# A change to a kernel

A Trainium2 kernel in Tile. Each change is traced through the code before it is run; then its result is given, and at the end why.

## The inputs

From the reference program:

~~~python
D_MODEL = 1024
BATCH = 1
SEQ = 1024
DEPTH = 2
CONV_WIDTH = D_MODEL // 2
CONV_HEADS = 8
CONV_K = 3
POOL_WIDTH = D_MODEL // 2
POOL_WINDOWS = (2, 4, 8, 16)
POOL_GROUPS = len(POOL_WINDOWS)
POOL_GROUP_DIM = POOL_WIDTH // POOL_GROUPS
MIX_WIDTH = CONV_WIDTH + POOL_WIDTH
IN_COLS = 4 * CONV_WIDTH + 2 * POOL_WIDTH
NORM_EPS = 1e-6
DEPTH_2 = 1
CHUNK = 64
Q_BLOCK = 128
GMLP_BLOCK = 128
A_GROUPS = 4
A_GDIM = 64
A_WIDTH = A_GROUPS * A_GDIM
B_HEADS = 4
B_QK_DIM = 64
B_V_DIM = 2 * B_QK_DIM
B_WIDTH = B_HEADS * B_V_DIM
C_HEADS = 4
C_HEAD_DIM = 64
C_WIDTH = C_HEADS * C_HEAD_DIM
IDX_HEADS = 8
IDX_DIM = 32
TOPK_MAX = 256
MIX_WIDTH_2 = A_WIDTH + B_WIDTH + C_WIDTH
FFN_HIDDEN = -(-8 * D_MODEL // (3 * 256)) * 256
OFF_A_U = 0
OFF_A_V = OFF_A_U + A_WIDTH
OFF_B_Q = OFF_A_V + A_WIDTH
OFF_B_K = OFF_B_Q + B_HEADS * 2 * B_QK_DIM
OFF_B_V = OFF_B_K + B_HEADS * 2 * B_QK_DIM
OFF_C_Q = OFF_B_V + B_WIDTH
OFF_C_K = OFF_C_Q + C_WIDTH
OFF_C_V = OFF_C_K + C_WIDTH
def setup_inputs(seed=0):
    out = dict(first_inputs(seed))
    for name, value in second_inputs(seed + 1).items():
        if name != "x":
            out[name + "_2"] = value
    return out
def setup_inputs(seed=0):
    import zlib
    import numpy as np
    out = dict(_drawn_inputs(seed))
    spreads = {}
    factors = {'gmlp_b_s_2': 3.404,
     'gmlp_ln_g_2': 7.49,
     'gmlp_ln_b_2': 37.571,
     'lam_q1_2': 4.993,
     'lam_k1_2': 3.666,
     'lam_k2_2': 3.278,
     'diff_subln_g_2': 5.303,
     'ln1_b_2': 2.675,
     'ln2_b_2': 2.84}
    for name, (base, spread) in spreads.items():
        noise = np.random.default_rng([zlib.crc32(name.encode()), seed]).standard_normal(out[name].shape)
        drawn = base * np.exp(spread * noise) if base else spread * noise
        out[name] = jnp.asarray(drawn.astype(out[name].dtype))
    for name, factor in factors.items():
        out[name] = (out[name] * factor).astype(out[name].dtype)
    return out
~~~

## The kernel

This version passes the check below. Parts that the changes do not touch are left out, as marked.

~~~python
import math
from collections import deque
from contextlib import ExitStack
import concourse.bass as bass
import concourse.tile as tile
from concourse import mybir
from concourse._compat import with_exitstack
F32 = mybir.dt.float32
F32R = mybir.dt.float32r
BF = mybir.dt.bfloat16
I32 = mybir.dt.int32
AF = mybir.ActivationFunctionType
OP = mybir.AluOpType
PSUM = bass.MemoryType.PSUM
DRAM = bass.MemoryType.DRAM
D = 1024
T = 1024
NT = 8
NSLOT = 41
FFN = 2816
NF = FFN // 128
ALPHA = 2.0 ** 0.25
GELU_C = math.sqrt(2.0 / math.pi)
NEG = -1.0e30
SLOPES = [2.0 ** (-8.0 * (h + 1) / 4) for h in range(4)]
WINDOWS = (2, 4, 8, 16)
BATCHES = ((0, 1), (2,), (3,), (4,), (5,), (6,), (7,))
B_Q, B_K, B_V, C_Q, C_K, C_V, I_Q = 512, 1024, 1536, 2048, 2304, 2560, 2816
I_TAIL = 2984
I_K_ROW, I_W_ROW = 88, 120
class WeightStream:
    def __init__(self, net):
        self.net = net
        self.src = []
        self.raw, self.parts = {}, {}
        self.n_dma = self.n_split = 0
        self.load_ahead, self.split_ahead = 3, 1
    def add(self, src):
        self.src.append(src)
        return len(self.src) - 1
    def _load(self, i):
        src = self.src[i]
        a, b = src.shape[1], src.shape[2]
        raw = self.net.rawp.tile([128, 1024], F32, name="wraw")[:, :a * b].rearrange("p (a b) -> p a b", a=a)
        self.net.nc.sync.dma_start(raw, src)
        self.raw[i] = raw
    def _split(self, i):
        net, raw = self.net, self.raw.pop(i)
        a, b = raw.shape[1], raw.shape[2]
        hi = net.slot("whi", F32R)[:, :a * b].rearrange("p (a b) -> p a b", a=a)
        lo = net.slot("wlo", F32R)[:, :a * b].rearrange("p (a b) -> p a b", a=a)
        net.nc.scalar.activation(hi, raw, AF.Copy)
        net.lo_engine().tensor_tensor(lo, raw, hi.bitcast(F32), op=OP.subtract)
        self.parts[i] = (hi, lo)
    def ahead(self, i, loads, splits):
        last = len(self.src) - 1
        while self.n_split <= min(i + splits, last):
            while self.n_dma <= min(max(i + loads, self.n_split), last):
                self._load(self.n_dma)
                self.n_dma += 1
            self._split(self.n_split)
            self.n_split += 1
        while self.n_dma <= min(i + loads, last):
            self._load(self.n_dma)
            self.n_dma += 1
    def get(self, i):
        self.ahead(i, self.load_ahead, self.split_ahead)
        return self.parts[i]
    def drop(self, i):
        self.parts.pop(i, None)
class Net:
    def __init__(self, ctx, tc, io, out, stop):
        self.tc, self.nc, self.io, self.out, self.stop = tc, tc.nc, io, out, stop
        self.consts = ctx.enter_context(tc.tile_pool(name="consts", bufs=1))
        self.small = ctx.enter_context(tc.tile_pool(name="small", bufs=6))
        self.dram = ctx.enter_context(tc.tile_pool(name="dram", bufs=1, space=DRAM))
        self.slots = ctx.enter_context(tc.tile_pool(name="slots", bufs=NSLOT))
        self.rawp = ctx.enter_context(tc.tile_pool(name="rawp", bufs=3))
        self.ps = self.extra = None
# ... lines 80 to 83 left out
        self.ws = WeightStream(self)
    def slot(self, name, dt=F32):
        return self.slots.tile([128, 1024], dt, name=name, tag="s")
    def xslot(self, name, dt=F32):
        return self.extra.tile([128, 1024], dt, name=name, tag="x")
    def sm(self, name, n, dt=F32, bufs=None):
        return self.small.tile([128, n], dt, name=name, bufs=bufs)
    def bank2(self):
        return self.ps.tile([128, 1024], F32, name="acc", tag="a", bufs=3)
    def bank1(self):
        return self.ps.tile([128, 512], F32, name="tp", tag="t", bufs=2)
    def lo_engine(self):
        return self.nc.vector if self.lo_dve else self.nc.gpsimd
    def mm(self, out, lhsT, rhs, start, stop):
        self.nc.tensor.matmul(out, lhsT=lhsT, rhs=rhs, start=start, stop=stop)
        if not self.in_bg:
            self.ticks += 1
            while self.bg and self.ticks >= self.bg[0][0]:
                self.ticks -= self.bg[0][0]
                self.run_one()
            if not self.bg:
                self.ticks = 0
    def run_one(self):
        fn = self.bg.popleft()[1]
        self.in_bg = True
        fn()
        self.in_bg = False
    def later(self, cost, fn, *a):
        self.bg.append((cost, lambda: fn(*a)))
    def drain(self):
        while self.bg:
            self.run_one()
        self.ticks = 0
    def mm3(self, out, w, x, first, last):
        self.mm(out, w[0], x[0], first, False)
        self.mm(out, w[0], x[1], False, False)
        self.mm(out, w[1], x[0], False, last)
    def rsqrt(self, dst, src, scale, eps):
        n = src.shape[-1]
        t = self.sm("rs_t", 8)[:, :n]
        self.nc.vector.tensor_scalar(t, src, scale, eps, op0=OP.mult, op1=OP.add)
        self.nc.gpsimd.tensor_tensor(dst, t, self.mhalf[:, :n], op=OP.pow)
    def split_psum(self, hi, lo, ps, scale=None):
        self.nc.scalar.activation(hi, ps, AF.Copy)
        self.nc.vector.tensor_tensor(lo, ps, hi.bitcast(F32), op=OP.subtract)
    def split_sbuf(self, hi, lo, src):
        self.nc.scalar.activation(hi, src, AF.Copy)
        self.lo_engine().tensor_tensor(lo, src, hi.bitcast(F32), op=OP.subtract)
    def rows_bcast(self, row, n):
        return bass.AP(tensor=row.tensor, offset=row.offset, ap=[[0, 128], [1, n]])
    def hslot(self, name):
        return {}
    def piece(self, store, kp, th, name):
        if (kp, th) not in store:
            store[kp, th] = tuple(self.slot(name + s, F32R).rearrange("p (a b) -> p a b", a=2)
                                  for s in ("h", "l"))
        return store[kp, th]
    def part(self, store, k, th):
        hi, lo = store[k // 2, th]
        return hi[:, k % 2, :], lo[:, k % 2, :]
    def setup(self):
        nc, io, C = self.nc, self.io, self.consts
        self.mhalf = C.tile([128, 8], F32, name="mhalf")
        nc.gpsimd.memset(self.mhalf, -0.5)
        ones = C.tile([128, 128], F32, name="ones")
        nc.gpsimd.memset(ones, 1.0)
        self.ones = ones
        self.ident = C.tile([128, 128], F32, name="ident")
        nc.gpsimd.affine_select(self.ident, ones, pattern=[[1, 128]], compare_op=OP.is_equal, fill=0.0,
                                base=0, channel_multiplier=-1)
        self.junk = C.tile([128, 1024], BF, name="junk")
        prow = C.tile([128, 128], F32, name="prow")
        nc.gpsimd.memset(prow, 0.0)
        def rows(r, ap, n):
            nc.sync.dma_start(prow[r:r + n, :], bass.AP(tensor=ap.tensor, offset=ap.offset,
                                                        ap=[[128, n], [1, 128]]))
        rows(68, io["c"], 8)
        rows(0, io["g_pre"], 16)
        self.xt = []
        for tt in range(8):
            self.xt.append(self.slot("xr"))
            nc.sync.dma_start(self.xt[-1], io["x"][0, tt * 128:(tt + 1) * 128, :])
            if tt == 1:
                rows(16, io["w_conv"], 24)
                rows(40, io["pool_scale"], 8)
                rows(48, io["ln1_g_2"], 8)
                rows(56, io["ln1_b_2"], 8)
                rows(64, io["gmlp_b_s_2"], 4)
        pt = self.bank2()[:, :128]
        nc.tensor.transpose(pt, prow, self.ident)
        self.col = C.tile([128, 128], F32, name="col")
        nc.vector.tensor_copy(self.col, pt)
        c = self.col[:, 68:76]
        th = C.tile([128, 8], F32, name="c_th")
        self.c_act = C.tile([128, 8], F32, name="c_act")
        nc.scalar.activation(th, c, AF.Tanh, scale=0.5)
        nc.vector.tensor_scalar(th, th, 1.0, 0.5, op0=OP.add, op1=OP.mult)
        nc.vector.tensor_mul(self.c_act, th, c)
        self.hps = C.tile([128, 8], F32, name="hps")
        nc.vector.tensor_scalar(self.hps, self.col[:, 40:48], 0.5, None, op0=OP.mult)
        self.inv = C.tile([128, 16], F32, name="inv")
        nc.gpsimd.iota(self.inv, pattern=[[1, 16]], base=1, channel_multiplier=0,
                       allow_small_or_imprecise_dtypes=True)
        nc.vector.reciprocal(self.inv, self.inv)
        self.g1s = [C.tile([128, 8], F32, name=f"g1s{l}") for l in range(2)]
        self.shift = [C.tile([128, 8], F32, name=f"shift{l}") for l in range(2)]
        self.gg = [None, None]
    def ada_begin(self, L, s):
        acc = self.slot("ada")
        self.nc.gpsimd.memset(acc, 0.0)
        self.nc.sync.dma_start(acc[0:1, :], self.io["b_ada"][L:L + 1, s * D:(s + 1) * D])
        return acc
    def ada_cols(self, L, acc, s, k0, ks):
        nc = self.nc
        p = self.bank1()
        for j in range(ks):
            nc.tensor.matmul(p[:, j:j + 1], lhsT=acc[:, (k0 + j) * 128:(k0 + j + 1) * 128], rhs=self.ones[:, :1],
                             start=True, stop=True)
        c = slice(k0, k0 + ks)
        if s == 0:
            nc.vector.tensor_copy(self.shift[L][:, c], p[:, :ks])
        else:
            nc.vector.scalar_tensor_tensor(self.g1s[L][:, c], p[:, :ks], 1.0, self.col[:, 8 * L + k0:8 * L + k0 + ks],
                                           op0=OP.add, op1=OP.mult)
    def ada_gate(self, L, acc):
        nc = self.nc
        for c in range(2):
            c = slice(c * 512, (c + 1) * 512)
            p = self.bank1()
            nc.tensor.matmul(p, lhsT=self.ones, rhs=acc[:, c], start=True, stop=True)
            nc.vector.tensor_tensor(self.gg[L][:, c], p, self.gg[L][:, c], op=OP.mult)
    def ada_later(self, L, sections, cost):
        todo = [(s, k) for s in sections for k in range(8)]
        raws, accs = {}, {}
        def load(s, k):
            raws[s, k] = self.slot("adaw")
            self.nc.sync.dma_start(raws[s, k], self.io["w_ada"][L, k * 128:(k + 1) * 128, s * D:(s + 1) * D])
            if k == 0:
                accs[s] = self.ada_begin(L, s)
            if k == 7 and s == 2:
                self.gg[L] = self.slot("gg")
                self.nc.sync.dma_start(self.gg[L], self.rows_bcast(self.io["g_post"][L:L + 1, :], D))
        def step(n):
            if n + 2 < len(todo):
                load(*todo[n + 2])
            if n < len(todo):
                s, k = todo[n]
                self.nc.vector.scalar_tensor_tensor(accs[s], raws.pop((s, k)), self.c_act[:, k:k + 1], accs[s],
                                                    op0=OP.mult, op1=OP.add)
            if n >= 2 and todo[n - 2][1] == 7:
                s = todo[n - 2][0]
                if s < 2:
                    self.ada_cols(L, accs.pop(s), s, 0, 8)
                else:
                    self.ada_gate(L, accs.pop(s))
        for n in range(2):
            self.later(cost, load, *todo[n])
        for n in range(len(todo) + 2):
            self.later(cost, step, n)
    def rms(self, x, name):
        ss = self.sm(name, 2)
        self.nc.scalar.activation(self.junk, x, AF.Square, accum_out=ss[:, 0:1])
        self.rsqrt(ss[:, 1:2], ss[:, 0:1], 1.0 / D, 1e-6)
        return ss[:, 1:2]
    def transpose_piece(self, store, kp, th, toks, scale, bias, name):
        nc = self.nc
        hi, lo = self.piece(store, kp, th, name)
        h = None if scale is None else (self.xslot if self.extra else self.slot)("tsc").rearrange("p (a b) -> p a b", a=2)
        for j in range(2):
            k = 2 * kp + j
            ps = self.bank1()
            for t in range(4):
                nc.tensor.transpose(ps[:, t * 128:(t + 1) * 128], toks[4 * th + t][:, k * 128:(k + 1) * 128], self.ident)
            if h is None:
                self.split_psum(hi[:, j, :], lo[:, j, :], ps)
            else:
                nc.scalar.activation(h[:, j, :], ps, AF.Identity, scale=scale[:, k:k + 1], bias=bias[:, k:k + 1])
        if h is not None:
            nc.vector.tensor_copy(hi, h)
            nc.vector.tensor_tensor(lo, h, hi.bitcast(F32), op=OP.subtract)
    def ftile(self, ps, w, H, th, first=True):
        hi, lo = w
        out = ps[:, th * 512:(th + 1) * 512]
        for k in range(8):
            self.mm3(out, (hi[:, k, :], lo[:, k, :]), self.part(H, k, th), k == 0, k == 7)
    def first_ftiles(self, ids, H):
        ws, ps = self.ws, [self.bank2() for _ in ids]
        for th in range(2):
            for n, i in enumerate(ids):
                self.ftile(ps[n], ws.get(i), H, th)
            if th == 0:
                self.drain()
        for i in ids:
            ws.drop(i)
        return ps
    def whole_ftile(self, i, H):
        ps = self.bank2()
        w = self.ws.get(i)
        for th in range(2):
            self.ftile(ps, w, H, th)
        self.ws.drop(i)
        return ps
    def token_batch(self, ids, order, Y, tts, cols=1024):
        pss = [self.bank2() for _ in tts]
        for n, k in enumerate(order):
# ... lines 289 to 300 left out
        ws, io = self.ws, self.io
        self.plan1 = []
        for L in range(2):
# ... lines 304 to 342 left out
            def add_down(gi=len(self.plan3) - 1, f0=f, nf=nf):
                self.plan3[gi][3] = [ws.add(io["w_down_2"][0][128 * j:128 * j + 128, :]
                                            .rearrange("(a p) f -> p a f", a=1)) for j in range(f0, f0 + nf)]
# ... lines 346 to 348 left out
    def silu2(self, ps, name, slot=None):
        nc = self.nc
        th = (slot or self.slot)(name + "t")
        nc.scalar.activation(th, ps, AF.Tanh, scale=0.5)
        nc.vector.scalar_tensor_tensor(th, th, 1.0, ps, op0=OP.add, op1=OP.mult)
        return th
    def put_y(self, Y, k, y):
        for th in range(2):
            hi, lo = self.piece(Y, k // 2, th, "y")
            s = y[:, th * 512:(th + 1) * 512]
            self.split_sbuf(hi[:, k % 2, :], lo[:, k % 2, :], s)
    def block1(self, L, H):
        nc = self.nc
        wp, ids, korder, wo = self.plan1[L]
        Y = {}
        st = {}
        pend = []
        def evac(kind, j, ps):
            if kind == "up":
                w = WINDOWS[j]
                p = self.pads.tile([128, 1040], F32, name="pp")
                nc.gpsimd.memset(p[:, :16], 0.0)
                nc.scalar.activation(p[:, 16:], ps, AF.Copy)
                s, step = p, 1
                while step < w:
                    n = self.pads.tile([128, 1040], F32, name="pw", bufs=2)
                    a = 2 * step - 1
                    nc.vector.tensor_tensor(n[:, a:], s[:, a:], s[:, a - step:1040 - step], op=OP.add)
                    s, step = n, 2 * step
                m = self.slot("pooled")
                nc.vector.scalar_tensor_tensor(m, s[:, 16:], 1.0 / w, p[:, 16:], op0=OP.mult, op1=OP.subtract)
                e = self.sm("edge", 16)
                nc.vector.tensor_tensor(e[:, :w], s[:, 16:16 + w], self.inv[:, :w], op=OP.mult)
                nc.vector.tensor_tensor(m[:, :w], e[:, :w], p[:, 16:16 + w], op=OP.subtract)
                hi, lo = self.slot("pmh", F32R), self.slot("pml", F32R)
                self.split_sbuf(hi, lo, m)
                st["m", j] = (hi, lo)
            elif kind == "gp":
                st["s", j] = self.silu2(ps, "gp")
                pend.append(lambda: mix(j))
            elif kind == "u":
                u = self.slot("u")
                nc.scalar.activation(u, ps, AF.Copy)
                st["u"] = u
            elif kind == "c":
                z = self.pads.tile([128, 1026], F32, name="z", bufs=1)
                nc.gpsimd.memset(z[:, :2], 0.0)
                nc.vector.tensor_tensor(z[:, 2:], ps, st["u"], op=OP.mult)
                a = self.slot("cv")
                col = [self.col[:, 16 + (L * 3 + t) * 4 + j:17 + (L * 3 + t) * 4 + j] for t in range(3)]
                nc.vector.tensor_scalar(a, z[:, 2:], col[2], None, op0=OP.mult)
                nc.vector.scalar_tensor_tensor(a, z[:, 1:1025], col[1], a, op0=OP.mult, op1=OP.add)
                nc.vector.scalar_tensor_tensor(a, z[:, 0:1024], col[0], a, op0=OP.mult, op1=OP.add)
                st["a"] = a
            elif kind == "g":
                s2 = self.silu2(ps, "ga")
                a = st["a"]
                nc.vector.scalar_tensor_tensor(a, a, 0.5, s2, op0=OP.mult, op1=OP.mult)
            else:
                y = self.slot("y")
                nc.vector.tensor_tensor(y, ps, st["a"], op=OP.mult)
                self.put_y(Y, j, y)
        def mix(g):
            hi, lo = st["m", g]
            wh, wl = self.ws.get(wp)
            ps = self.bank2()
            for th in range(2):
                s = slice(th * 512, (th + 1) * 512)
                self.mm3(ps[:, s], (wh[:, g, :], wl[:, g, :]), (hi[:, s], lo[:, s]), True, True)
            y = self.slot("y")
            nc.vector.scalar_tensor_tensor(y, ps, self.hps[:, 4 * L + g:4 * L + g + 1], st["s", g],
                                           op0=OP.mult, op1=OP.mult)
            self.put_y(Y, 4 + g, y)
        self.ws.get(wp)
        first = ids[:3]
        pss = self.ready if L == 0 else self.first_ftiles([i for _, _, i in first], H)
        self.ready = None
        self.ws.ahead(ids[3][2], 2, 1)
        for (kind, j, _), ps in zip(first, pss):
            evac(kind, j, ps)
        if L == 0:
            self.ada_later(0, (2,), 12)
        self.ada_later(1, (0, 1, 2), 30) if L == 0 else None
        for kind, j, i in ids[3:]:
            ps = self.whole_ftile(i, H)
            if pend:
                pend.pop(0)()
            evac(kind, j, ps)
        H.clear()
        self.drain()
        def ysl(k, tt):
            hi, lo = self.part(Y, k, tt // 4)
            s = slice((tt % 4) * 128, (tt % 4) * 128 + 128)
            return hi[:, s], lo[:, s]
        last = L == 1
        xs, xn, Hn = {}, {}, {}
        src = self.io["x"][0] if L == 0 else self.xd[0]
        dst = self.dram.tile([T, D], F32, name=f"xd{L}")
        self.xd = getattr(self, "xd", []) + [dst]
        def loadx(tt):
            if tt < 8:
                xs[tt] = self.slot("xr")
                nc.sync.dma_start(xs[tt], src[tt * 128:(tt + 1) * 128, :])
        for tt in range(3):
            loadx(tt)
        sc = (None, None) if last else (self.g1s[1], self.shift[1])
        toks = xs if last else xn
        for tts in BATCHES:
            if tts[0] == 7:
                self.ws.ahead(wo[-1], 3, 3)
            if tts[0] == 5:
                for kp in range(4):
                    self.later(24, self.transpose_piece, Hn, kp, 0, toks, sc[0], sc[1], "h")
            if tts[0] == 4:
                for kp in range(4):
                    Y.pop((kp, 0))
            pss = self.token_batch(wo, korder, ysl, tts)
            loadx(tts[-1] + 2)
            pair = list(zip(pss, tts))
            sss = [self.rms(ps, "po_ss") for ps, _ in pair]
            for (ps, tt), ss in zip(pair, sss):
                t = self.slot("pt")
                nc.vector.scalar_tensor_tensor(t, ps, ss, self.gg[L], op0=OP.mult, op1=OP.mult)
                nc.vector.tensor_tensor(xs[tt], xs[tt], t, op=OP.add)
            for _, tt in pair:
                nc.sync.dma_start(dst[tt * 128:(tt + 1) * 128, :], xs[tt])
            if not last:
                sss = [self.rms(xs[tt], "pn_ss") for _, tt in pair]
                for (_, tt), ss in zip(pair, sss):
                    xn[tt] = self.slot("xn")
                    nc.vector.tensor_scalar(xn[tt], xs[tt], ss, None, op0=OP.mult)
        for i in wo:
            self.ws.drop(i)
        self.gg[L] = None
        self.drain()
        for n, kp in enumerate(range(4)):
            self.later(40 if n == 0 else 8, self.transpose_piece, Hn, kp, 1, toks, sc[0], sc[1], "h")
        return Hn
    def start(self):
        nc = self.nc
        xn = {}
        ids = [i for _, _, i in self.plan1[0][1][:3]]
        H = {}
        acc = {s: self.slot("ada") for s in (1, 0)}
        for s in (1, 0):
            nc.gpsimd.memset(acc[s], 0.0)
            nc.sync.dma_start(acc[s][0:1, :], self.io["b_ada"][0:1, s * D:(s + 1) * D])
        w = self.io["w_ada"][0].rearrange("(k p) f -> p k f", p=128)
        raws = {}
        def load(kp):
            for s in (1, 0):
                for k0 in (0, 4):
                    raw = raws[kp, s, k0] = self.slot("adaw").rearrange("p (k f) -> p k f", k=4)
                    c0 = s * D + kp * 256
                    nc.sync.dma_start(raw, w[:, k0:k0 + 4, c0:c0 + 256])
        def sums(kp):
            for s in (1, 0):
                a = acc[s][:, kp * 256:(kp + 1) * 256]
                for k in range(8):
                    nc.vector.scalar_tensor_tensor(a, raws[kp, s, k - k % 4][:, k % 4, :],
                                                   self.c_act[:, k:k + 1], a, op0=OP.mult, op1=OP.add)
        load(0)
        self.ws.ahead(ids[-1], 0, -9)
        for t0 in (0, 4):
            xs = self.xt[t0:t0 + 4]
            sss = [self.rms(x, "pn_ss") for x in xs]
            for n, (x, ss) in enumerate(zip(xs, sss)):
                xn[t0 + n] = self.slot("xn")
                nc.vector.tensor_scalar(xn[t0 + n], x, ss, None, op0=OP.mult)
        self.xt = None
        sums(0)
        self.ws.ahead(ids[-1], 0, 0)
        load(1)
        pss = [self.bank2() for _ in ids]
        for kp in range(4):
            for s in (1, 0):
                self.ada_cols(0, acc[s], s, 2 * kp, 2)
            if kp < 2:
                load(kp + 2)
            for th in range(2):
                self.transpose_piece(H, kp, th, xn, self.g1s[0], self.shift[0], "h")
            if kp < 3:
                sums(kp + 1)
            for th in range(2):
                for i, ps in zip(ids, pss):
                    hi, lo = self.ws.parts[i]
                    for j in range(2):
                        k = 2 * kp + j
                        self.mm3(ps[:, th * 512:(th + 1) * 512], (hi[:, k, :], lo[:, k, :]), self.part(H, k, th),
                                 k == 0, k == 7)
        for i in ids:
            self.ws.drop(i)
        self.ready = pss
        return H
    def rep_rows(self, dst, src, row, n):
        for r in range(128 // n):
            self.nc.sync.dma_start(dst[r * n:(r + 1) * n, :], src[row:row + n, :])
    def attention_consts(self):
        nc, io = self.nc, self.io
        self.dist = self.slot("dist")
        nc.gpsimd.iota(self.dist, pattern=[[1, 1024]], base=-896, channel_multiplier=-1,
                       allow_small_or_imprecise_dtypes=True)
        nc.scalar.activation(self.dist, self.dist, AF.Abs)
        nc.gpsimd.tensor_scalar(self.dist, self.dist, -1.0, None, op0=OP.mult)
        nc.gpsimd.memset(self.dist[:64, 960:], NEG)
        self.cqs = self.consts.tile([128, 2], F32, name="cqs")
        for h in range(4):
            nc.gpsimd.memset(self.cqs[64 * (h % 2):64 * (h % 2) + 64, h // 2:h // 2 + 1], 0.125 / SLOPES[h])
        lam = self.xslot("lam")[:, :256].rearrange("p (a b) -> p a b", a=4)
        for n, name in enumerate(("lam_q1_2", "lam_k1_2", "lam_q2_2", "lam_k2_2")):
            nc.sync.dma_start(lam[:, n, :], self.rows_bcast(io[name], 64))
        e = self.consts.tile([128, 4], F32, name="lam_e")
        for n in range(2):
# ... lines 562 to 564 left out
        lam_init = 0.8 - 0.6 * math.exp(0.0)
        nc.vector.tensor_tensor(e[:, 2:3], e[:, 1:2], e[:, 0:1], op=OP.subtract)
        nc.vector.tensor_scalar(e[:, 3:4], e[:, 2:3], -lam_init, None, op0=OP.add)
        self.neg_lam = e[:, 3:4]
        self.subg = self.consts.tile([128, 128], F32, name="subg")
        nc.sync.dma_start(self.subg, self.rows_bcast(io["diff_subln_g_2"], 128))
        nc.vector.tensor_scalar(self.subg, self.subg, 1.0 - lam_init, None, op0=OP.mult)
    def gmlp_consts(self):
        nc, io = self.nc, self.io
        raw = self.slot("gws")[:, :512].rearrange("p (g s) -> p g s", g=4)
        nc.sync.dma_start(raw, io["gmlp_w_s_2"][0].rearrange("g t s -> t g s"))
        gc = self.slot("gconst")
        self.wsT = gc[:, :512].rearrange("p (g s) -> p g s", g=4)
        self.alg, self.alb = gc[:, 512:768], gc[:, 768:]
        ps = self.bank2()[:, :512].rearrange("p (g s) -> p g s", g=4)
        for g in range(4):
            nc.tensor.transpose(ps[:, g, :], raw[:, g, :], self.ident)
        nc.vector.tensor_scalar(self.wsT, ps, 0.5, None, op0=OP.mult)
        nc.gpsimd.memset(self.wsT[64:, :, :64], 0.0)
        self.bs = self.consts.tile([128, 4], F32, name="bs")
        nc.vector.tensor_scalar(self.bs, self.col[:, 64:68], 0.5, None, op0=OP.mult)
        nc.sync.dma_start(self.alg, self.rows_bcast(io["gmlp_ln_g_2"], 256))
        nc.sync.dma_start(self.alb, self.rows_bcast(io["gmlp_ln_b_2"], 256))
    def keep(self, ps, name, scale=1.0):
        t = self.xslot("pj")
        self.nc.scalar.activation(t, ps, AF.Copy, scale=scale)
        d = self.dram.tile([128, T], F32, name=name)
        self.nc.sync.dma_start(d, t)
        return d, t
    def indexer(self, pss):
# ... lines 595 to 597 left out
        self.iw = self.consts.tile([128, 8, 8], F32, name="iw")
        ps = self.bank2().rearrange("p (a b) -> p a b", a=8)
        for tt in range(8):
            nc.tensor.transpose(ps[:, tt, :], tail_sb[:, tt * 128:(tt + 1) * 128], self.ident)
        nc.vector.tensor_scalar(self.iw, ps[:, :, I_W_ROW:I_W_ROW + 8], 8 ** -0.5 * 32 ** -0.5, None, op0=OP.mult)
        st = {}
        def stack_load(key, src, row):
            st[key] = self.slot("ist")
            self.rep_rows(st[key], src, row, 32)
        def stack_split(key):
            raw = st.pop(key)
            s = self.slot("iss", F32R)
            nc.scalar.activation(s, raw, AF.Copy)
            for a, b in ((64, 128),) if key != "k" else ((32, 64), (96, 128)):
                nc.vector.tensor_tensor(s[a:b, :], raw[a:b, :], s[a:b, :].bitcast(F32), op=OP.subtract)
            st["s", key] = s
# ... lines 614 to 643 left out
    VT, AT = (6, 5, 3), (7, 4, 2)
    def select_begin(self):
        nc, C = self.nc, self.consts
        f = lambda name, dt=F32: C.tile([128, 6], dt, name=name)
# ... lines 648 to 658 left out
    def cs(self, i):
        return slice(self.kc[i], self.kc[i] + 1)
    def count(self, i, op, value, out):
        g = self.slot("ct")[:, :128 * (i + 1)]
        self.nc.vector.tensor_scalar(g, self.score[i], value, None, op0=op, op1=OP.add, accum_out=out)
        return g
    def select_sign(self, i):
        self.count(i, OP.is_ge, 0.0, self.k_cnt[:, self.cs(i)])
    def select_sign_all(self):
        nc = self.nc
        nc.vector.tensor_scalar(self.k_t, self.k_cnt, 256.0, None, op0=OP.is_ge)
        nc.vector.tensor_scalar(self.k_sig, self.k_t, 2.0, -1.0, op0=OP.mult, op1=OP.add)
        nc.vector.tensor_scalar(self.k_m, self.k_need, -1.0, 256.0, op0=OP.mult, op1=OP.add)
        nc.vector.tensor_tensor(self.k_m, self.k_m, self.k_t, op=OP.mult)
        nc.vector.tensor_tensor(self.k_need, self.k_need, self.k_m, op=OP.add)
        nc.vector.tensor_copy(self.k_thr, self.k_need)
        for i in self.AT:
            c = self.cs(i)
            nc.vector.tensor_scalar(self.k_thr[:, c], self.k_need[:, c], 2.0, -128.0 * (i + 1), op0=OP.mult, op1=OP.add)
        self.next_cand(slice(0, 6), 30)
    def next_cand(self, g, bit):
        self.nc.vector.tensor_scalar(self.k_cand[:, g], self.k_bits[:, g], 1 << bit, None, op0=OP.bitwise_or)
    def flip(self, i):
        nc, s = self.nc, self.score[i]
        nc.vector.tensor_scalar(s, s, self.k_sig[:, self.cs(i)], None, op0=OP.mult)
        nc.gpsimd.memset(s[:64, 128 * i + 64:], NEG)
    def odd(self, i):
        self.odds[i] = self.slot("odd")[:, :128 * (i + 1)]
        self.nc.vector.tensor_scalar(self.odds[i].bitcast(I32), self.score[i].bitcast(I32), 1, None, op0=OP.bitwise_or)
    def bit_counts(self):
        cand = self.k_cand.bitcast(F32)
        for i in self.AT:
            c = self.cs(i)
            self.nc.scalar.activation(self.junk[:, :128 * (i + 1)], self.odds[i], AF.Sign, bias=cand[:, c],
                                      accum_out=self.k_cnt[:, c])
        for i in self.VT:
            c = self.cs(i)
            self.count(i, OP.is_ge, cand[:, c], self.k_cnt[:, c])
    def bit_update(self, g, bit):
        nc = self.nc
        t, b = self.k_t[:, g], self.k_bits.bitcast(F32)[:, g]
        nc.vector.tensor_tensor(t, self.k_cnt[:, g], self.k_thr[:, g], op=OP.is_ge)
        nc.vector.tensor_tensor(t, t, self.k_cand.bitcast(F32)[:, g], op=OP.mult)
        nc.vector.tensor_tensor(b, b, t, op=OP.max if g.start == 0 else OP.min)
        if bit:
            self.next_cand(g, bit - 1)
    def last_counts(self):
        for i in self.VT:
            c = self.cs(i)
            self.count(i, OP.is_ge, self.k_cand.bitcast(F32)[:, c], self.k_cnt[:, c])
# ... lines 709 to 740 left out
    def select(self, cost):
        self.later(1, self.select_begin)
        self.odds = {}
        tiles = range(2, 8)
# ... lines 745 to 760 left out
        for i in tiles:
            self.later(20, self.select_mask, i)
    def token_proj(self, ids, H, tts):
        pss = [self.bank2().rearrange("p (a b) -> p a b", a=2) for _ in range(2)]
        for kp in range(4):
# ... lines 766 to 779 left out
        q, th = w("gq"), w("gt")
        nc.scalar.activation(q, ps, AF.Square)
        nc.vector.tensor_scalar(q, q, 0.044715, 1.0, op0=OP.mult, op1=OP.add)
        nc.vector.tensor_tensor(q, q, ps, op=OP.mult)
        nc.scalar.activation(th, q, AF.Tanh, scale=GELU_C)
        nc.vector.scalar_tensor_tensor(th, th, 1.0, ps, op0=OP.add, op1=OP.mult)
# ... lines 786 to 805 left out
    def gmlp_out(self, th, x, o):
        nc = self.nc
        ps = self.bank2().rearrange("p (a b) -> p a b", a=2)
        for a in range(2):
            for g in range(4):
                nc.tensor.matmul(ps[:, a, g * 64:(g + 1) * 64], lhsT=self.wsT[:, g, :],
                                 rhs=x[:, a, g * 64:(g + 1) * 64], start=True, stop=True)
        for a in range(2):
            for g in range(4):
                s = slice(g * 64, (g + 1) * 64)
                nc.vector.scalar_tensor_tensor(o[:, a, s], ps[:, a, s], self.bs[:, g:g + 1], th[:, a, s],
                                               op0=OP.add, op1=OP.mult)
    def block2_proj(self, H):
        nc, ws, plan = self.nc, self.ws, self.plan2
# ... lines 820 to 845 left out
        def put_cv(n, t):
            ps = self.bank2()
            for tt in range(8):
                nc.tensor.transpose(ps[:, tt * 128:(tt + 1) * 128], t[:, tt * 128:(tt + 1) * 128], self.ident)
            v = self.slot("cv")
            nc.scalar.activation(v, ps, AF.Copy)
            self.cv[n] = v.rearrange("p (a b) -> p a b", a=8)
# ... lines 853 to 859 left out
        M = self.M = {}
        ws.load_ahead, ws.split_ahead = 1, 0
        todo = []
        outs = {}
        def finish(th):
            for kp_th in (th,):
                hi, lo = self.piece(M, 0, th, "m")
                ps = self.bank2().rearrange("p (a b) -> p a b", a=2)
                for j in range(2):
                    for t in range(4):
                        o = outs[2 * th + t // 2]
                        nc.tensor.transpose(ps[:, j, t * 128:(t + 1) * 128], o[:, t % 2, j * 128:(j + 1) * 128],
                                            self.ident)
                self.split_psum(hi, lo, ps)
# ... lines 874 to 892 left out
    def attention(self, pools):
# ... lines 894 to 896 left out
        turns = [0]
        def load(kind, h, m):
            if kind == "d":
                q, k, row = self.qk["bq", h], self.qk["bk", h], 64 * m
            else:
                q, k, row = self.qk["cq", h // 2], self.qk["ck", h // 2], 64 * (h % 2)
            rq, rk = self.slot("rq"), self.slot("rk")
            self.rep_rows(rq, q, row, 64)
            self.rep_rows(rk, k, row, 64)
            st["raw", kind, h, m] = (rq, rk)
        def stack(kind, h, m, part):
            rq, rk = st["raw", kind, h, m]
            if part == 0:
                st["qk", kind, h, m] = tuple(self.slot(n, F32R) for n in ("qs", "kh", "kl"))
            qs, kh, kl = st["qk", kind, h, m]
            if part == 0:
                nc.scalar.activation(kh, rk, AF.Copy)
                nc.gpsimd.tensor_tensor(kl, rk, kh.bitcast(F32), op=OP.subtract)
            else:
                nc.vector.tensor_copy(qs, rq)
                nc.gpsimd.tensor_tensor(qs[64:, :], rq[64:, :], qs[64:, :].bitcast(F32), op=OP.subtract)
        def logits(kind, h, i):
# ... lines 919 to 923 left out
            for m in range(maps):
                qs, kh, kl = st["qk", kind, h, m]
                ps = qk_ps.tile([128, 1024], F32, name="qk", tag="q")
# ... lines 927 to 939 left out
        def combine(kind, h, i):
            es, s = st["e", kind, h, i]
            r = self.sm("at_r", 4, bufs=8)
            if kind == "c":
                nc.vector.reciprocal(r[:, 0:1], s[:, 0:1])
            else:
                nc.vector.reciprocal(r[:, 0:2], s[:, 0:2])
                nc.vector.tensor_scalar(r[:, 2:3], s[:, 0:1], r[:, 1:2], self.neg_lam, op0=OP.mult, op1=OP.mult)
                nc.vector.scalar_tensor_tensor(es[0], es[1], r[:, 2:3], es[0], op0=OP.mult, op1=OP.add)
            st["e", kind, h, i] = (es[0], r)
        def turn(kind, h, i):
            e, r = st.pop(("e", kind, h, i))
            aT = self.slot("aT").rearrange("p (a b) -> p a b", a=8)
            for c in range(0, i + 1, 4):
                w = min(4, i + 1 - c)
                ps = tr_ps.tile([128, 4, 128], F32, name="tr", tag="t")
# ... lines 956 to 963 left out
        def value(kind, h, i, first):
            aT, r = st.pop(("t", kind, h, i))
            ps = pv_ps.tile([128, 512], F32, name="pv", tag="v")
# ... lines 967 to 984 left out
        def headnorm(h):
            o, ss = st["o", h], st["ss", h]
            self.rsqrt(ss[:, 8:], ss[:, :8], 1.0 / 128, 1e-5)
            for i in range(8):
                nc.vector.scalar_tensor_tensor(o[:, i, :], o[:, i, :], ss[:, 8 + i:9 + i], self.subg,
                                               op0=OP.mult, op1=OP.mult)
        def place(key, k):
            o = st.pop(key)
            ps = qk_ps.tile([128, 1024], F32, name="qk", tag="q")
            for tt in range(8):
                nc.tensor.transpose(ps[:, tt * 128:(tt + 1) * 128], o[:, tt, :], self.ident)
            for th in range(2):
                hi, lo = self.piece(self.M, k // 2, th, "m")
                self.split_psum(hi[:, k % 2, :], lo[:, k % 2, :], ps[:, th * 512:(th + 1) * 512])
        tiles = (7, 0, 6, 1, 5, 2, 4, 3)
        items = [(kind, h, i) for kind in "dc" for h in range(4) for i in tiles]
        when = {}
        def at(n, fn, *a):
            when.setdefault(n, []).append((fn, a))
# ... lines 1004 to 1015 left out
        N = len(items)
# ... lines 1017 to 1029 left out
    def layernorm(self, x):
        nc = self.nc
        st = self.sm("ln_st", 12).rearrange("p (a s) -> p a s", a=2)
        mv = self.sm("ln_mv", 4)
        for c in range(2):
            nc.vector.bn_stats(st[:, c, :], x[:, c * 512:(c + 1) * 512])
        nc.vector.bn_aggr(mv[:, 0:2], st)
        self.rsqrt(mv[:, 2:3], mv[:, 1:2], 1.0, 1e-5)
        nc.vector.tensor_scalar(x, x, mv[:, 0:1], mv[:, 2:3], op0=OP.subtract, op1=OP.mult)
        return x
    def block2_out(self):
        nc, M, io = self.nc, self.M, self.io
# ... lines 1042 to 1048 left out
        xs, xn, Hn, acc = {}, {}, {}, {}
        def loadx(tt):
            if tt < 8:
                xs[tt] = self.slot("xr")
                nc.sync.dma_start(xs[tt], self.xd[1][tt * 128:(tt + 1) * 128, :])
        def residual(tt):
            acc[tt] = xn[tt]
            nc.gpsimd.tensor_tensor(acc[tt], acc[tt], ag, op=OP.mult)
            nc.gpsimd.tensor_tensor(acc[tt], acc[tt], ab, op=OP.add)
        def msl(k, tt):
            hi, lo = self.part(M, k, tt // 4)
            s = slice((tt % 4) * 128, (tt % 4) * 128 + 128)
            return hi[:, s], lo[:, s]
        for tt in range(3):
# ... lines 1063 to 1081 left out
        for n, kp in enumerate(range(4)):
            self.later(40 if n == 0 else 8, self.transpose_piece, Hn, kp, 1, xn, g1, b1, "h")
        for tt in range(8):
            self.later(24, residual, tt)
        return Hn, acc
    def ffn(self, H, acc):
        nc, ws, io = self.nc, self.ws, self.io
        st = {}
        hid = {}
        def gate(f, ps):
            st[f] = self.silu2(ps, "fg", self.xslot)
        def up(f, ps):
            h = st.pop(f)
            nc.vector.scalar_tensor_tensor(h, ps, 0.5, h, op0=OP.mult, op1=OP.mult)
            hi, lo = self.slot("hh", F32R), self.slot("hl", F32R)
            self.split_sbuf(hi, lo, h)
            hid[f] = (hi, lo)
        def hsl(k, tt):
            hi, lo = hid[k]
            s = slice(tt * 128, (tt + 1) * 128)
            return hi[:, s], lo[:, s]
        seq = []
        for gi, (nf, f0, tiles, _) in enumerate(self.plan3):
# ... lines 1105 to 1113 left out
        for (fn, f, _), ps in zip(first, pss):
# ... lines 1115 to 1141 left out
def body(ctx, tc, io, out, stop=None):
# ... lines 1143 to 1145 left out
    pool = lambda n, bufs, **k: tc.tile_pool(name=n, bufs=bufs, reuse_waits="tile", **k)
    with pool("ps", 1, space=PSUM) as net.ps:
        net.setup()
        net.plan()
        H = net.start()
        with pool("pads", 2) as net.pads:
            for L in range(2):
                H = net.block1(L, H)
# ... lines 1154 to 1164 left out
    net.ws.load_ahead, net.ws.split_ahead = 3, 1
    with pool("ps2", 1, space=PSUM) as net.ps:
        net.ffn(*net.block2_out())
_INS = ['x', 'c', 'w_ada', 'b_ada', 'g_pre', 'w_in', 'w_conv', 'w_pool', 'pool_scale', 'w_out', 'g_post', 'w_in_2',
        'gmlp_w_s_2', 'gmlp_b_s_2', 'gmlp_ln_g_2', 'gmlp_ln_b_2', 'lam_q1_2', 'lam_k1_2', 'lam_q2_2', 'lam_k2_2',
        'diff_subln_g_2', 'w_out_2', 'ln1_g_2', 'ln1_b_2', 'w_gu_2', 'w_down_2', 'ln2_g_2', 'ln2_b_2']
def kernel(**inputs):
# ... lines 1172 to 1175 left out
    arrays, io = {}, {}
    for name in _INS:
        a = np.ascontiguousarray(inputs[name])
        arrays[f"in_{name}_dram"] = a
        io[name] = nc.dram_tensor(f"in_{name}_dram", a.shape, mybir.dt.from_np(a.dtype), kind="ExternalInput").ap()
    out = nc.dram_tensor("out_0_dram", (1, T, D), F32, kind="ExternalOutput").ap()
# ... lines 1182 to 1186 left out
~~~

## The check

Each version is built for the chip and then run in the instruction-level simulator with its race detector on. The run must end, and the outputs must be finite and agree with the reference within bounds. A version can fail by a data race, a semaphore race, a deadlock, NaN or inf, wrong values, a read of memory that it has not written, or a refusal by the build. The simulator fills memory that was never written with NaN and refuses most reads of bytes that still belong to an earlier tile. Tile gives a tile its slot at its first write; tiles of one tag take their slots in the order in which the code first writes them, while other ready work may be reordered; a deadlock over slots is found when the kernel is built. The race detector takes semaphore waits and drains, with what follows from them, as order. Queue order serves between TensorE's matmuls and transposes, except in the row-tile case below; on another engine it does not order a compute instruction's write after an earlier compute instruction's read, whatever the distance. It also counts as data races, when nothing orders them, two engines on one PSUM bank and 32-partition quadrant, reads included; two matmuls from different row tiles of one tiling mode into one bank and quadrant; and two Pool instructions in which different Q7 cores both read or both write the same 16 partitions, the cores being counted from each operand's start partition. A wait on an engine's compute instruction covers its earlier compute instructions. Most reads of SBUF or PSUM bytes last written under another tensor's name are refused, padding included.

## Change 1, to the kernel above

~~~diff
--- before.py
+++ after.py
@@ -157,20 +157,32 @@
         def rows(r, ap, n):
             nc.sync.dma_start(prow[r:r + n, :], bass.AP(tensor=ap.tensor, offset=ap.offset,
                                                         ap=[[128, n], [1, 128]]))
-        rows(68, io["c"], 8)
-        rows(0, io["g_pre"], 16)
         self.xt = []
         for tt in range(8):
             self.xt.append(self.slot("xr"))
             nc.sync.dma_start(self.xt[-1], io["x"][0, tt * 128:(tt + 1) * 128, :])
+            if tt == 0:
+                rows(0, io["g_pre"], 16)
+                rows(68, io["c"], 8)
+                rows(76, io["b_ada"], 8)
             if tt == 1:
                 rows(16, io["w_conv"], 24)
                 rows(40, io["pool_scale"], 8)
                 rows(48, io["ln1_g_2"], 8)
                 rows(56, io["ln1_b_2"], 8)
                 rows(64, io["gmlp_b_s_2"], 4)
-        pt = self.bank2()[:, :128]
-        nc.tensor.transpose(pt, prow, self.ident)
+        self.prow = prow
+        self.inv = C.tile([128, 16], F32, name="inv")
+        nc.gpsimd.iota(self.inv, pattern=[[1, 16]], base=1, channel_multiplier=0,
+                       allow_small_or_imprecise_dtypes=True)
+        nc.vector.reciprocal(self.inv, self.inv)
+        self.g1s = [C.tile([128, 8], F32, name=f"g1s{l}") for l in range(2)]
+        self.shift = [C.tile([128, 8], F32, name=f"shift{l}") for l in range(2)]
+        self.gg = [None, None]
+    def setup_cols(self):
+        nc, C = self.nc, self.consts
+        pt = self.bank1()[:, :128]
+        nc.tensor.transpose(pt, self.prow, self.ident)
         self.col = C.tile([128, 128], F32, name="col")
         nc.vector.tensor_copy(self.col, pt)
         c = self.col[:, 68:76]
@@ -181,13 +193,6 @@
         nc.vector.tensor_mul(self.c_act, th, c)
         self.hps = C.tile([128, 8], F32, name="hps")
         nc.vector.tensor_scalar(self.hps, self.col[:, 40:48], 0.5, None, op0=OP.mult)
-        self.inv = C.tile([128, 16], F32, name="inv")
-        nc.gpsimd.iota(self.inv, pattern=[[1, 16]], base=1, channel_multiplier=0,
-                       allow_small_or_imprecise_dtypes=True)
-        nc.vector.reciprocal(self.inv, self.inv)
-        self.g1s = [C.tile([128, 8], F32, name=f"g1s{l}") for l in range(2)]
-        self.shift = [C.tile([128, 8], F32, name=f"shift{l}") for l in range(2)]
-        self.gg = [None, None]
     def ada_begin(self, L, s):
         acc = self.slot("ada")
         self.nc.gpsimd.memset(acc, 0.0)
@@ -427,8 +432,8 @@
         for (kind, j, _), ps in zip(first, pss):
             evac(kind, j, ps)
         if L == 0:
-            self.ada_later(0, (2,), 12)
-        self.ada_later(1, (0, 1, 2), 30) if L == 0 else None
+            self.ada_later(0, (2,), 27)
+        self.ada_later(1, (0, 1, 2), 27) if L == 0 else None
         for kind, j, i in ids[3:]:
             ps = self.whole_ftile(i, H)
             if pend:
@@ -485,48 +490,71 @@
             self.later(40 if n == 0 else 8, self.transpose_piece, Hn, kp, 1, toks, sc[0], sc[1], "h")
         return Hn
     def start(self):
-        nc = self.nc
-        xn = {}
+        nc, io = self.nc, self.io
         ids = [i for _, _, i in self.plan1[0][1][:3]]
-        H = {}
-        acc = {s: self.slot("ada") for s in (1, 0)}
-        for s in (1, 0):
-            nc.gpsimd.memset(acc[s], 0.0)
-            nc.sync.dma_start(acc[s][0:1, :], self.io["b_ada"][0:1, s * D:(s + 1) * D])
-        w = self.io["w_ada"][0].rearrange("(k p) f -> p k f", p=128)
-        raws = {}
+        w = io["w_ada"][0].rearrange("(k p) f -> p k f", p=128)
+        acc = self.slot("ada")
+        raws, H, xT = {}, {}, {}
         def load(kp):
-            for s in (1, 0):
+            for s in (0, 1):
                 for k0 in (0, 4):
                     raw = raws[kp, s, k0] = self.slot("adaw").rearrange("p (k f) -> p k f", k=4)
                     c0 = s * D + kp * 256
                     nc.sync.dma_start(raw, w[:, k0:k0 + 4, c0:c0 + 256])
+        def raw(kp, s, k):
+            return raws[kp, s, k - k % 4][:, k % 4, :]
         def sums(kp):
-            for s in (1, 0):
-                a = acc[s][:, kp * 256:(kp + 1) * 256]
+            a = acc[:, kp * 256:(kp + 1) * 256]
+            for k in range(8):
+                nc.vector.scalar_tensor_tensor(a, raw(kp, 1, k), self.c_act[:, k:k + 1], a, op0=OP.mult, op1=OP.add)
+        def columns(kp):
+            p = self.bank1()
+            for j in range(2):
                 for k in range(8):
-                    nc.vector.scalar_tensor_tensor(a, raws[kp, s, k - k % 4][:, k % 4, :],
-                                                   self.c_act[:, k:k + 1], a, op0=OP.mult, op1=OP.add)
+                    nc.tensor.matmul(p[:, j:j + 1], lhsT=raw(kp, 0, k)[:, j * 128:(j + 1) * 128],
+                                     rhs=self.c_act[:, k:k + 1], start=k == 0, stop=k == 7)
+            c = slice(2 * kp, 2 * kp + 2)
+            nc.vector.tensor_tensor(self.shift[0][:, c], p[:, :2], self.col[:, 76 + 2 * kp:78 + 2 * kp], op=OP.add)
+            self.ada_cols(0, acc, 1, 2 * kp, 2)
+        def modulate(kp):
+            for th in range(2):
+                h = xT.pop((kp, th))
+                hi, lo = self.piece(H, kp, th, "h")
+                for j in range(2):
+                    k = 2 * kp + j
+                    nc.scalar.activation(h[:, j, :], h[:, j, :], AF.Identity, scale=self.g1s[0][:, k:k + 1],
+                                         bias=self.shift[0][:, k:k + 1])
+                nc.vector.tensor_copy(hi, h)
+                nc.vector.tensor_tensor(lo, h, hi.bitcast(F32), op=OP.subtract)
         load(0)
-        self.ws.ahead(ids[-1], 0, -9)
-        for t0 in (0, 4):
-            xs = self.xt[t0:t0 + 4]
-            sss = [self.rms(x, "pn_ss") for x in xs]
-            for n, (x, ss) in enumerate(zip(xs, sss)):
-                xn[t0 + n] = self.slot("xn")
-                nc.vector.tensor_scalar(xn[t0 + n], x, ss, None, op0=OP.mult)
+        nc.gpsimd.memset(acc, 0.0)
+        nc.sync.dma_start(acc[0:1, :], io["b_ada"][0:1, D:2 * D])
+        self.ws.ahead(ids[0], 2, -9)
+        load(1)
+        for th in range(2):
+            xs = self.xt[4 * th:4 * th + 4]
+            for x, ss in zip(xs, [self.rms(x, "pn_ss") for x in xs]):
+                nc.vector.tensor_scalar(x, x, ss, None, op0=OP.mult)
+            if th == 0:
+                self.setup_cols()
+            for kp in range(4):
+                ps = self.bank2().rearrange("p (a b) -> p a b", a=2)
+                for j in range(2):
+                    k = 2 * kp + j
+                    for t in range(4):
+                        nc.tensor.transpose(ps[:, j, t * 128:(t + 1) * 128], xs[t][:, k * 128:(k + 1) * 128],
+                                            self.ident)
+                xT[kp, th] = self.slot("xT").rearrange("p (a b) -> p a b", a=2)
+                nc.scalar.activation(xT[kp, th], ps, AF.Copy)
         self.xt = None
         sums(0)
+        columns(0)
+        modulate(0)
         self.ws.ahead(ids[-1], 0, 0)
-        load(1)
         pss = [self.bank2() for _ in ids]
         for kp in range(4):
-            for s in (1, 0):
-                self.ada_cols(0, acc[s], s, 2 * kp, 2)
             if kp < 2:
                 load(kp + 2)
-            for th in range(2):
-                self.transpose_piece(H, kp, th, xn, self.g1s[0], self.shift[0], "h")
             if kp < 3:
                 sums(kp + 1)
             for th in range(2):
@@ -536,6 +564,9 @@
                         k = 2 * kp + j
                         self.mm3(ps[:, th * 512:(th + 1) * 512], (hi[:, k, :], lo[:, k, :]), self.part(H, k, th),
                                  k == 0, k == 7)
+                if kp < 3 and th == 0:
+                    columns(kp + 1)
+                    modulate(kp + 1)
         for i in ids:
             self.ws.drop(i)
         self.ready = pss
~~~

### Trace

1. Hunks in order.
 - `setup`: `rows(...)` loads for `g_pre` and `c` move inside the loop at `tt == 0`; a new `rows(76, io["b_ada"], 8)` fills `prow` rows 76 to 83. `inv`, `g1s`, `shift`, `gg` stay in `setup`; `self.prow` is kept.
 - `setup_cols`: the transpose of `prow` moves here, using tag "t" (`bank1`) instead of "a".
 - `block1`: background costs 12 and 30 become 27 and 27.
 - `start`: one `acc` (s = 1) instead of two; the shift is summed by matmul in `columns`; `xs` is normalised in place; raw transposes go to `xT` slots, and `modulate` applies scale and bias in place before the split.
 - `start`, main loop: `columns(kp + 1)` and `modulate(kp + 1)` run between th 0 and th 1 of each kp below 3.

2. Rows of `prow`. `rows(r, ap, n)` reads n·128 contiguous elements from the tensor's offset through `[[128, n], [1, 128]]`. For `b_ada`, 8·128 = 1024 elements from offset 0 are layer 0, columns 0 to 1023, which is section s = 0. Rows used: 0–15 g_pre, 16–39 w_conv, 40–47, 48–55, 56–63, 64–67, 68–75 c, 76–83 b_ada. Nothing overlaps, and row 83 is under 128. `memset(prow, 0.0)` comes first, so the remaining rows hold zero. Tile orders each DMA after the memset by overlap, and the transpose after all of them. After transposing, `col[:, 76 + k]` holds `b_ada[0, k*128 + p]`, the shift bias in column k. `columns(kp)` reads `76 + 2*kp:78 + 2*kp`; for kp = 3 that is 82:84, the last two rows. It closes.

3. Is anything read from `self.col` before `setup_cols`? The lines that the change moves up in `setup` use `iota`, `reciprocal` and tile allocations only. `body` calls `setup`, `plan`, `start`. In `start`, `load`, `rms` and the in-place `tensor_scalar` do not touch `col` or `c_act`; `sums(0)` and `columns(0)` come after the loop in which `setup_cols` runs at th == 0. `rms` uses `mhalf`, `junk`, `small`, all present. The body of `plan` is partly left out, but its printed lines only build sources. Closed by `if th == 0: self.setup_cols()`.

4. `rms` list: `[self.rms(x, "pn_ss") for x in xs]` makes four tiles of tag "pn_ss", bufs 6, used at once by the zipped `tensor_scalar`. `zip(xs, [...])` evaluates the list first, so four live, and of the second half's four at least two reuse released ones. `rs_t` is also six deep and lives briefly. `tensor_scalar(x, x, ss)` writes over `x` exactly element for element, single source, same address: full overlap, not a shifted partial overlap. The Trainium skill's warning on 2x_2P concerns partial overlap, where port 1 overtakes; identical addresses read each element before writing it. In-place `tensor_scalar(th, th, ...)` has the same form. Does anyone need raw x later? `block1` for L == 0 takes `src = self.io["x"][0]` and reloads from DRAM, so the SBUF copy is free to change.

5. Transposes: `ps` is a 1024-column fp32 tile, two banks, viewed `[128, 2, 512]`; `ps[:, j, t*128:(t+1)*128]` is one 512-byte part of bank j. `xs[t][:, k*128:...]` with k = 2kp + j: token tile 4·th + t, features k. So `xT[kp, th][:, j, :]` holds feature k (partition) by 512 tokens of half th. It matches the layout of `piece(store, kp, th)`, `(p (a b))` with a = 2. The Copy activation reads 1024 fp32 over two banks into a slot; shapes `[128,2,512]` agree on both sides. The matmuls into one bank and the ScalarE reader are ordered by Tile per bank.

6. PSUM tags. "a" has 3 tiles of two banks = 6 banks, "t" 2 tiles of one bank = 2 banks: 8 of 8. The transposes cycle 8 "a" tiles, each freed after its Copy. Then `pss = [self.bank2() for _ in ids]` takes all three for the main loop. Does anything else ask for "a" while they live? `columns` uses `bank1`, `ada_cols` uses `bank1`, `modulate` uses no PSUM. `pss` stays live through `self.ready`, as before. The first mm3 on each `pss` is `start`; the "a" slots were released by the Copies, which precede. No circle: `xT` Copies wait only for transposes.

7. Does `columns` keep one accumulation group intact? In `p`, column j runs k = 0..7 with `start=k == 0`, then column 1 runs likewise. The groups are sequential, not interleaved: j = 0 finishes before j = 1 starts. Start on j = 1 clears written bits for the whole bank but not data, by the Trainium skill's PSUM page; column 0's finished sum stays. The output is one column per group, and `p[:, :2]` is then read by VectorE. Both columns were written. `ada_cols(0, acc, 1, 2*kp, 2)` takes another "t" bank. Fine.

8. Operand values: `lhsT=raw(kp,0,k)[:, j*128:(j+1)*128]` is `[128 rows of input, 128 outputs]`, fp32; `rhs=self.c_act[:, k:k+1]` fp32. Result [output, 1] = sum over p of w[k·128+p, kp·256 + j·128 + o]·c[k·128+p], column index k' = 2kp + j. Shift goes to `shift[0][:, 2kp:2kp+2]`, correct. For s = 1, `acc` row 0 starts with `b_ada[0, D:2D]`, rest zero; `sums` adds w·c per partition; `ada_cols` reduces with ones, adds 1.0 and multiplies `col[:, 8*0 + k0 : ...]` = g_pre for layer 0. Correct. `acc` memset precedes the DMA in code, overlapping row 0, so Tile orders them.

9. `raws` reading: `raws[kp, s, k - k % 4][:, k % 4, :]` uses keys k0 = 0 or 4; loaded by `load(kp)`. Loads: 0, 1 before; at kp = 0 load(2), kp = 1 load(3). `sums(kp+1)` at kp = 0 needs 1, at 1 needs 2, at 2 needs 3. All loaded earlier in code.

10. Slots of tag "s", 41, in first-write order. x: 8. `acc` is first written by its memset, after load(0)'s 4 raws; so 8 + 4 + 1 = 13. load(1) adds 4: 17. The `ws.ahead(ids[0], 2, -9)` call with splits −9: ids[0] + −9; `n_split <= min(i − 9, last)` must be false.

11. What is ids[0]? `plan1` lines are left out; an index below 9 makes the loop false. The old call used ids[-1], with −9 as well; if ids are 1, 2, 3 or so, ids[0] − 9 is smaller still and false too. The load count is then `n_dma <= ids[0] + 2`, at most three raw tiles in `rawp` bufs 3 if ids[0] = 0. If `wp` were index 0 and ids 1..3, four loads against three bufs: then the fourth waits for a split, which comes in `ahead(ids[-1], 0, 0)` after. With consecutive ids, ids[0] + 2 equals ids[-1], the same loads as the passing call. The later load waits on an SP queue, though: would load(1), issued after on the sync queue, be blocked behind it?

12. If a fourth raw load were stuck, the following loads wait for a split of raw 0, which needs ScalarE; the split is coded after `modulate(0)`, itself needing load(0) only, which precedes the call. load(1) is not needed until after `ahead`. Slots for hi and lo come after xT, and those depend on x and load(0). So even then no circle arises.

13. Continue slots: xT: 8 slots → 25 with x (8), acc, raws 8. x of half th is released after its transposes. `modulate(0)` writes h/l for (0,0) and (0,1): 4 slots. Before that, x's 8 are freeable, load(0)'s 4 after `sums(0)` and `columns(0)`. Without any release: 25 + 4 = 29, then splits of three weights add 6: 35. At kp = 0: load(2) 4 → 39. By then x (8), raws of kp 0 (4) and xT (0,*) (2) are all done: the live figure is 25. A split weight's hi/lo stay until the drop: 6. Modulate adds 4 and frees 2 each: peak at kp = 1 is acc 1, weights 6, xT 4 remaining, H 8, raws 8 = 27. At the end: H 16, weights 6. Even if `wp` is split too, +2. Below 41.

14. Ordering on release: `setup_cols` needs `prow` DMAs, which are on the sync queue with the x loads, ahead of load(0). The transpose in `setup_cols` precedes the main transposes on PE and waits for the DMAs and for GpSimd's writes of `prow` and `ident`. No wait on a later slot.

15. Main loop: at kp = 0, th = 0 matmuls read `part(H, k, 0)`; H (0,0) and (0,1) exist from `modulate(0)`. After th = 0, `columns(1)`, `modulate(1)` create (1,0) and (1,1). kp = 1 reads those; kp = 3 reads those made at kp = 2. `self.part` indexes `store[k // 2, th]` = (kp, th). Good. All 8 k accumulate with start at k == 0 and stop at k == 7 per th half; each half is its own bank. The `columns` matmuls with `start` land in "t" banks, clearing nothing in `pss`.

16. Does `self.mm` with `bg` matter? In `start` `bg` is empty, so `ticks` resets. `columns` uses `nc.tensor.matmul` directly.

17. `modulate`: the ACT in place on `h[:, j, :]` with `scale` and `bias` APs, Identity, the same function as in `transpose_piece`. Then `tensor_copy(hi, h)` rounds to F32R and `lo = h - hi`. Identical arithmetic. `shift[0]` and `g1s[0]` columns 2kp, 2kp+1 are written by `columns(kp)` first. `piece` makes both hi and lo and both j halves are written by the whole-tile copy.

18. Costs 27/27 in `block1`: section order s = 2 layer 0, then layer 1; `self.drain()` before the token batches empties the queue whatever the costs. `gg[0]` is thus ready. Slots: `ada_later` holds up to three `adaw` at once plus accs and gg. Cost 12 gave layer 0's gate faster; 20 entries at 27 take 540 ticks; layer 1's 28 entries take 756 rather than 840. Total 1296 against 1080 before. A `whole_ftile` gives 48 mm ticks, and `mix` 6. `ids` length: `pss` of 3 then the rest; with 20 tiles in all, 17 · 48 = 816, plus 24: 840. Before, 240 + 600 of 840, i.e. 20 of 28 layer-1 steps done, 8 drained. After, 540 + 300, so 11 of 28 done and 17 drained at `self.drain()`, when H is cleared. The peak of live slots before that is no higher than with steps further advanced: `gg` comes later, and `acc` of layer 1 later.

19. After drain: same state. During the drain, load n+2 needs a slot, released when step n−1 is done; no circle since every release is an earlier instruction. Y's 32 halves' slots: Y 16, H 16, weights 2 to 4, adaw 3, acc 1 to 2, gg 1 to 2, working tiles; the order of first writes shifts slightly, with H's last reader coded before the drain.
Under the old costs the same mix of acc, adaw, and working tiles stood beside full H and Y, so the peak kind is unchanged, with `gg[0]` then also present.

20. Forecast. The riskiest new access is `columns`: two accumulation groups in one "t" bank, closed by k being the inner loop with `start=k == 0`, and the bias columns 76 to 83, closed by `rows(76, io["b_ada"], 8)`. Slots, banks and H order hold on the printed lines. The residue is the unseen tile ids. A pass is expected.

Verdict before the run: it passes the check (chance of passing: 85 in 100).

### Result

The version deadlocked.

~~~text
DeadlockException: Deadlock detected!
Tile acc_209 (needed by I-210, InstMatmult from kernel.py::545) is waiting for a slot of tag 'a' of pool 'ps' (bufs=3); all of that tag's slots are held by acc_176, acc_187, acc_198.
Tile wraw_131 (needed by I-132, InstDMACopy from kernel.py::45) is waiting for a slot of tag 'wraw' (without tag= or offset=, a tile's tag is its name) of pool 'rawp' (bufs=3); all of that tag's slots are held by wraw_125, wraw_127, wraw_129.
If the tiles on a line above must be live at the same time, raise bufs= for their tag or give some of them another tag.
  line 1213, in kernel: with tile.TileContext(nc) as tc, ExitStack() as ctx:
~~~

## Trying a fix

Both lines of the message belong to one circle. `wraw_125`, `wraw_127` and `wraw_129` fill `rawp`; `wraw_131` is a fourth load from `self.ws.ahead(ids[0], 2, -9)`, which splits nothing. The new `load(1)` follows it on the sync queue. Its `adaw` tiles precede every `xT` in tag "s", so no `xT` may be written first. The Copies therefore cannot empty `acc_176`, `acc_187` and `acc_198` (kp 0 to 2 of th 0), and `acc_209`, for kp 3, has no bank. The splits that would free `rawp` take their "s" slots after `xT`. Step 12 missed that tag order. The first call must issue only as many loads as `rawp` holds, three. Lowering its count keeps weights ahead of `load(1)`; a fourth buffer would cost SBUF.

~~~diff
--- before.py
+++ after.py
@@ -530,5 +530,5 @@
         nc.gpsimd.memset(acc, 0.0)
         nc.sync.dma_start(acc[0:1, :], io["b_ada"][0:1, D:2 * D])
-        self.ws.ahead(ids[0], 2, -9)
+        self.ws.ahead(ids[0], 1, -9)
         load(1)
         for th in range(2):
~~~

Three loads fit `rawp`, so `load(1)` runs, `xT` gets slots and the Copies free tag "a". The fourth load moves to `ahead(ids[-1], 0, 0)`; it still waits for the first split, but the next sync load, `load(2)`, is coded after the splits and feeds none of them. With four weights split, first writes through `load(2)` total 41 before any release, and x is free by then. The left-out tile order in `block1` under the 27/27 costs remains the risk. Chance of passing: 86 in 100.

The patched version passed the check.

The pass bears out the cause, and one lowered count cures the fault without added order; no chip run was made. What it gives up is one early weight load. "The first call must issue only as many loads as `rawp` holds" is too strong: placing `load(1)` before that call would also break the circle. The forecast's "four weights split" guesses at the left-out `plan1` lines and is only likely. That a count of 1 means three loads also rests on those lines, since it needs `ids[0]` to be 1; the four loads in the message and the pass agree with that.

## Why change 1 failed

The check's rule decides: tiles of one tag are first written in code order. The fourth load, waiting for a buffer, held back `load(1)` behind it on the sync queue, and by that rule every later tile of tag "s" as well. The starting kernel's `self.ws.ahead(ids[-1], 0, -9)` likely queued the same loads, but there `load(1)` came after the splits, which protected it.

On a chip. The build stops while the instructions are being ordered, so no program exists and nothing reaches a chip.

The trace in hindsight. Step 12 went wrong. It supposed a fourth load, then said "load(1) is not needed until after `ahead`" and found no circle. No data of `load(1)` is needed by then, but its slots come before those of `xT`, which `modulate(0)` reads. Its claim that `modulate(0)` needs "load(0) only" is therefore false, and so is "those depend on x and load(0)". Step 11 had asked the right question about the sync queue, but leaned on "the same loads as the passing call" without noticing that the diff moves `load(1)` from after the splits to before the transposes. Step 6 ("No circle") falls with it, and so does step 20's "Slots, banks and H order hold on the printed lines". Step 14 speaks of `setup_cols`, whose DMAs precede the stuck load, and it holds. Steps 10 and 13 counted slots, but the order was decisive, not the total.

Step 18 miscounts: `ada_later(0, (2,), ...)` queues 2 + 10 = 12 entries, not 20, so the costs total 144 + 840 = 984 before and 40 · 27 = 1080 after. `IN_COLS` gives 24 column tiles, so 21 remain, not 17. Its counts of steps done and drained fall with these numbers. This has no bearing on the failure, and the patched version passes with both costs at 27.

To carry over. When a change moves loads ahead of the work that frees a prefetch pool, count the loads issued before the first release against `bufs`. If one must wait, follow what sits behind it on its queue and which later tiles of a shared tag must take slots after those.
